# A change to a kernel

A Trainium2 kernel in Tile for eight cores. Each change is traced through the code before it is run; then its result is given, and at the end why.

## The inputs

From the reference program:

~~~python
D_MODEL = 1024
BATCH = 1
SEQ = 512
DEPTH = 2
D_FF = 2816
N_EVEN = (DEPTH + 1) // 2
N_ODD = DEPTH // 2
S5_WIDTH = D_MODEL // 2
S5_GROUP = 16
S5_GROUPS = S5_WIDTH // S5_GROUP
S5_STATE = 64
GLA_HEADS = 4
GLA_DK = D_MODEL // 4 // GLA_HEADS
GLA_DV = D_MODEL // 2 // GLA_HEADS
GLA_RANK = 16
GLA_GATE_NORM = 16.0
RET_HEADS = 8
RET_DK = D_MODEL // RET_HEADS
RET_DV = 2 * D_MODEL // RET_HEADS
ROPE_BASE = 10000.0
CHUNK = 64
EPS = 1e-6
AB_IN = S5_WIDTH + 2 * GLA_HEADS * GLA_DK + 2 * GLA_HEADS * GLA_DV + 2 * GLA_RANK
AB_OUT = S5_WIDTH + GLA_HEADS * GLA_DV
RET_IN = 2 * RET_HEADS * RET_DK + 2 * RET_HEADS * RET_DV
RET_OUT = RET_HEADS * RET_DV
kernel_name = 'hybrid_s5_gla_retention_macaron_encoder'
_first_inputs = setup_float32
_narrow_inputs = setup_float32
~~~

The reference program's inputs, by name, type and shape, before any split over the cores:

~~~text
x: bfloat16 [1, 512, 1024]
ffn1_norm: bfloat16 [2, 1024]
ffn1_w1: bfloat16 [2, 1024, 5632]
ffn1_w2: bfloat16 [2, 2816, 1024]
mix_norm: bfloat16 [2, 1024]
ffn2_norm: bfloat16 [2, 1024]
ffn2_w1: bfloat16 [2, 1024, 5632]
ffn2_w2: bfloat16 [2, 2816, 1024]
ab_w_in: bfloat16 [1, 1024, 2080]
s5_lambda_re: bfloat16 [1, 2, 32, 64]
s5_lambda_im: bfloat16 [1, 2, 32, 64]
s5_b_re: bfloat16 [1, 2, 32, 64, 16]
s5_b_im: bfloat16 [1, 2, 32, 64, 16]
s5_c_re: bfloat16 [1, 2, 32, 16, 64]
s5_c_im: bfloat16 [1, 2, 32, 16, 64]
s5_log_dt: bfloat16 [1, 2, 32]
s5_d: bfloat16 [1, 512]
s5_w_glu: bfloat16 [1, 512, 512]
gla_w_gk: bfloat16 [1, 2, 16, 256]
gla_b_gk: bfloat16 [1, 2, 256]
gla_norm: bfloat16 [1, 512]
ab_w_out: bfloat16 [1, 1024, 1024]
ret_w_in: bfloat16 [1, 1024, 6144]
ret_norm: bfloat16 [1, 2048]
ret_w_out: bfloat16 [1, 2048, 1024]
final_norm: bfloat16 [1024]
~~~

## The kernel

This version passes the check below. Parts that the changes do not touch are left out, as marked.

~~~python
import math
import numpy as np
import ml_dtypes
from concourse import mybir
import concourse.bass as bass
BF = mybir.dt.bfloat16
F32 = mybir.dt.float32
I32 = mybir.dt.int32
ACT = mybir.ActivationFunctionType
OP = mybir.AluOpType
GROUPS = [list(range(8))]
EPS = 1e-6
MAGIC = 12582912.0
TWO_PI = 6.283185
DFF = 352
PUMP = 360
_dbg = None
def input_shard_spec():
    r = ("core_a", "core_b", "hbm")
    return {
        "ffn1_w2": (None, r, None), "ffn2_w2": (None, r, None),
        "s5_lambda_re": (None, None, r, None), "s5_lambda_im": (None, None, r, None),
        "s5_b_re": (None, None, r, None, None), "s5_b_im": (None, None, r, None, None),
        "s5_c_re": (None, None, r, None, None), "s5_c_im": (None, None, r, None, None),
        "s5_log_dt": (None, None, r), "s5_d": (None, r),
        "gla_norm": (None, r), "ret_norm": (None, r), "ret_w_out": (None, r, None),
    }
def _tables():
# ... lines 29 to 49 left out
    kk = np.tile(np.concatenate([np.arange(9), 8 * np.arange(64)])[None], (128, 1))
# ... lines 51 to 64 left out
    t["decay"] = bf(np.concatenate(dm, 0))
    return t
def kernel(tc, ins, outs):
    nc = tc.nc
    pid = nc.partition_id()
    V, S, T = nc.vector, nc.scalar, nc.tensor
    tabs = {k: nc.inline_tensor(v, name="tab_" + k) for k, v in _tables().items()}
    out = outs[0]
    with tc.sbuf_pool(name="cst", bufs=1) as cst, tc.sbuf_pool(name="wk", bufs=2) as wk, \
# ... lines 74 to 76 left out
        def P(shape, dt=F32):
            return pmm.tile(shape, dt, name="mm")
        def Q(shape, dt=F32):
            return psm.tile(shape, dt, name="sm")
        def ld(dst, src, eng=None):
            (eng or nc.sync).dma_start(out=dst, in_=src)
        xin = cst.tile([64, 1024], BF, name="xin")
        for hf in range(2):
            ld(xin[hf * 32:(hf + 1) * 32, :], ins["x"][0, bass.ds(pid * 32 + hf * 256, 32), :])
        ident = cst.tile([128, 128], BF, name="ident")
        ld(ident[:], tabs["ident"][:, :], S)
        grow = cst.tile([56, 128], BF, name="grow")
        ld(grow[0:16, :], ins["ffn1_norm"][:, :].rearrange("l (c p) -> (l c) p", p=128), S)
        ldt = cst.tile([128, 2, 2], BF, name="ldt")
        for q in range(2):
            ld(ldt[q * 64:(q + 1) * 64, :, :],
               ins["s5_log_dt"][0, :, :].rearrange("d (gp q) -> q d gp", q=2)[q].partition_broadcast(64), S)
        lam = []
        for nm in ("s5_lambda_re", "s5_lambda_im"):
            r = cst.tile([128, 2, 2], BF, name=nm)
            ld(r[:], ins[nm][0, :, :, :].rearrange("d (gp q) n -> (q n) d gp", q=2), S)
            lam.append(r)
        for nm, off in (("mix_norm", 16), ("ffn2_norm", 32)):
            ld(grow[off:off + 16, :], ins[nm][:, :].rearrange("l (c p) -> (l c) p", p=128), S)
        ld(grow[48:56, :], ins["final_norm"][:].rearrange("(c p) -> c p", p=128), S)
        pieces = []
        def later(dst, src):
            n = 2
            for d in dst.shape:
                n *= d
            pieces.append((dst, src, n))
        def pump(kb, gate=None):
            left = kb * 1024
            while pieces and left > 0:
                dst, src, n = pieces.pop(0)
                dma = nc.sync.dma_start(out=dst, in_=src)
                if gate is not None:
                    tc.add_manual_dep(dma.ins, gate.ins.name,
                                      mybir.DependencyInfo(mybir.DependencyClass.Sync, mybir.DependencyReason.DATA),
                                      reason="pace loads")
                left -= n
        def need(*tiles):
            names = {t.tensor.name if hasattr(t, "tensor") else t[:].tensor.name for t in tiles}
            while any(p[0].tensor.name in names for p in pieces):
                pump(1)
        def tile_ffn(i):
            return (cst.tile([128, 8, 704], BF, name="w1_%d" % i, tag="w1", bufs=2),
                    cst.tile([128, 3, 1024], BF, name="w2_%d" % i, tag="w2", bufs=2))
        def load_ffn(i, w1, w2, l, step=4):
            a, b = tile_ffn(i)
            for k in range(0, 8, step):
                for h in range(2):
                    later(a[:, k:k + step, h * DFF:(h + 1) * DFF],
                          w1[l, k * 128:(k + step) * 128, bass.ds(pid * DFF + h * 2816, DFF)].rearrange("(k p) f -> p k f", p=128))
            for k in range(2):
                later(b[:, k, :], w2[l, k * 128:k * 128 + 128, :])
            later(b[0:96, 2, :], w2[l, 256:352, :])
            return a, b
        ffw = [load_ffn(0, ins["ffn1_w1"], ins["ffn1_w2"], 0, 8)]
        pump(1400)
        def const(nm, shape, dt):
            r = cst.tile(shape, dt, name="c_" + nm)
            later(r[:], tabs[nm][:, :].rearrange("p (a b) -> p a b", a=shape[1]) if len(shape) == 3 else tabs[nm][:, :])
            return r
        kk = const("kk", [128, 73], F32)
        bmat = []
        for nm in ("s5_b_re", "s5_b_im"):
            r = cst.tile([128, 2, 2, 16], BF, name=nm)
# ... lines 145 to 148 left out
        for nm in ("s5_c_re", "s5_c_im"):
            r = cst.tile([16, 2, 4, 64], BF, name=nm)
# ... lines 151 to 153 left out
        dsk = cst.tile([16, 4], BF, name="dsk")
# ... lines 155 to 158 left out
        wa = cst.tile([128, 8, 416], BF, name="wa")
        for c0, n, off in ((0, 64, pid * 64), (64, 32, 2048), (96, 64, pid * 64 + 1536), (160, 64, h0 * 64 + 512),
                           (224, 64, h0 * 64 + 768), (288, 64, pid * 64 + 1024), (352, 64, h0 * 256 - pid * 64 + 1088)):
            src = win[0, :, off:off + n] if isinstance(off, int) else win[0, :, bass.ds(off, n)]
            later(wa[:, :, c0:c0 + n], src.rearrange("(k p) f -> p k f", p=128))
        wgk = cst.tile([128, 128], BF, name="wgk")
        nc.gpsimd.memset(wgk[:], 0.0)
        bgk = cst.tile([128, 1], BF, name="bgk")
# ... lines 167 to 169 left out
        gnr = cst.tile([64, 1], BF, name="gnr")
# ... lines 171 to 174 left out
        wglu = cst.tile([128, 8, 512], BF, name="wglu", tag="bigB")
        wab = cst.tile([128, 8, 1024], BF, name="wab", tag="bigA")
# ... lines 177 to 179 left out
        for lo, off in ((0, 512), (64, 0)):
# ... lines 181 to 186 left out
        dec = cst.tile([128, 4, 512], BF, name="dec")
        later(dec[:], tabs["decay"][bass.ds(pid * 128, 128), :].rearrange("p (a b) -> p a b", a=4))
        rnr = cst.tile([128, 2], BF, name="rnr")
        later(rnr[:], ins["ret_norm"][0, :].rearrange("(k p) -> p k", p=128))
        ffw.append(load_ffn(2, ins["ffn1_w1"], ins["ffn1_w2"], 1, 4))
        wr = cst.tile([128, 8, 768], BF, name="wr", tag="bigA")
        for c0, n, off in ((0, 128, pid * 128), (128, 128, pid * 128 + 1024), (256, 256, pid * 256 + 2048),
                           (512, 256, pid * 256 + 4096)):
            later(wr[:, :, c0:c0 + n], ins["ret_w_in"][0, :, bass.ds(off, n)].rearrange("(k p) f -> p k f", p=128))
        wro = cst.tile([128, 2, 1024], BF, name="wro", tag="bigB")
        for k in range(2):
            later(wro[:, k, :], ins["ret_w_out"][0, k * 128:k * 128 + 128, :])
        ffw.append(load_ffn(3, ins["ffn2_w1"], ins["ffn2_w2"], 1, 4))
        ones = cst.tile([128, 128], BF, name="ones")
        V.memset(ones[:], 1.0 / 1024)
        xT = cst.tile([128, 2, 8, 32], F32, name="xT")
# ... lines 203 to 205 left out
        for hf in range(2):
            V.tensor_copy(xT[:, hf], xps[:, :, hf * 32:(hf + 1) * 32])
        gps = Q([128, 56], BF)
        T.transpose(gps[:], grow[:], ident[0:56, 0:56])
        gain = cst.tile([128, 56], F32, name="gain")
        V.tensor_copy(gain[:], gps[:])
        eps = cst.tile([128, 1], F32, name="eps")
        V.memset(eps[:], EPS)
        one11 = cst.tile([1, 1], F32, name="one11")
        V.memset(one11[:], 1.0)
        def rsqrt(E, src, p, n, scale, tag):
            m = wk.tile([p, n], F32, name="rq_m" + tag)
            y = wk.tile([p, n], F32, name="rq_y" + tag)
            t = wk.tile([p, n], F32, name="rq_t" + tag)
            V.tensor_scalar(m[:], src, scale, EPS, OP.mult, OP.add)
            E.tensor_scalar(y[:].bitcast(I32), m[:].bitcast(I32), -0.5, 1595932665.0, OP.mult, OP.add)
            for a, b in ((-0.703952253, 1.6819141), (-0.5, 1.5)):
                E.tensor_tensor(t[:], y[:], y[:], OP.mult)
                if E is V:
                    V.scalar_tensor_tensor(t[:], t[:], a, m[:], OP.mult, OP.mult)
                    V.scalar_tensor_tensor(y[:], t[:], b, y[:], OP.add, OP.mult)
                else:
                    E.tensor_tensor(t[:], t[:], m[:], OP.mult)
                    E.tensor_scalar(t[:], t[:], a, b, OP.mult, OP.add)
                    E.tensor_tensor(y[:], t[:], y[:], OP.mult)
            return y
        r_own = [cst.tile([128, 32], F32, name="r_own%d" % hf) for hf in range(2)]
        def bcast(dst, src, stream, before=None, **kw):
            with tc.collective(replica_groups=GROUPS, shared_outs=[dst], sems=1, stream=stream) as cc:
                if before:
                    before()
                (r,) = cc.sems
                inc = cc.remote_dma_broadcast_einops(dst, src, remote_sem=r, **kw)
                cc.wait_inc(r, inc, acquire=[dst])
        dbg = (lambda i: _dbg("x%d" % i, xT[:].rearrange("p h c t -> p h (c t)"))) if _dbg else (lambda i: None)
        def chain(hf, gi, update):
            h = wk.tile([128, 8, 32], BF, name="hn%d" % hf, bufs=1)
            ev = wk.tile([128, 8, 8, 32], BF, name="ev%d" % hf, bufs=1)
            rg = wk.tile([128, 8, 32], F32, name="rg%d" % hf, bufs=1)
            evs[hf], rgs[hf] = ev, rg
            sq = wk.tile([128, 256], BF, name="sq")
            def before():
                update()
                if hf == 1 and gi:
                    dbg({2: 0, 4: 1, 1: 2, 3: 3, 5: 4}[gi])
                V.tensor_tensor(h[:], xT[:, hf], gain[:, gi * 8:gi * 8 + 8].unsqueeze(2).to_broadcast([128, 8, 32]), OP.mult)
                S.activation(sq[:], xT[:, hf].rearrange("p c t -> p (c t)"), ACT.Square)
            bcast(ev[:], h[:], "AB"[hf], before, repeat="R p c t -> S p c R t")
            yield
            ms = Q([128, 32])
            for c in range(8):
                T.matmul(ms[:], ones[:], sq[:, c * 32:(c + 1) * 32], start=c == 0, stop=c == 7)
            def stats():
                r = rsqrt(nc.gpsimd, ms[:], 128, 32, 1.0, "n")
                nc.gpsimd.tensor_copy(r_own[hf][:], r[:])
            bcast(rg[:], r_own[hf][:], "rA" if hf == 0 else "rB", stats, repeat="R p t -> S p R t")
            yield
        evs, rgs = [None, None], [None, None]
        rrow = lambda hf: rgs[hf][:].rearrange("p r t -> p (r t)")
        def scatter(hf, part):
            ss = wk.tile([128, 256], BF, name="ss%d" % hf, bufs=1)
            with tc.collective(replica_groups=GROUPS, shared_outs=[ss[:]], shared_ins=[part], sems=1, stream="AB"[hf]) as cc:
                (r,) = cc.sems
                inc = cc.remote_dma_broadcast_einops(ss[:], part, remote_sem=r, reduce="R p S f -> S p f", op=OP.add)
                cc.wait_inc(r, inc, acquire=[ss[:]], acquire_for_writing=[part])
            return ss
        def project_out(hf, w, kts, rhs, evac):
            part = wk.tile([128, 8, 8, 32], BF, name="part%d" % hf, bufs=1)
            last = len(kts) - 1
            pss = {}
            def mm(mp, u, kt):
                if mp not in pss:
                    pss[mp] = P([128, 2, 256])
                m = mp * 2 + u
                T.matmul(pss[mp][:, u, :], w[0:kts[kt], kt, m * 128:(m + 1) * 128], rhs[0:kts[kt], kt, :],
                         start=kt == 0, stop=kt == last)
            for mp in range(4):
                if mp == 0:
                    for m_ in (0, 1):
                        for kt in range(last):
                            mm(m_, 0, kt)
                for kt in range(last if mp < 2 else 0, last + 1):
                    mm(mp, 0, kt)
                for kt in range(last + 1):
                    mm(mp, 1, kt)
                evac(mp, part[:, :, mp * 2:mp * 2 + 2, :].rearrange("p s m t -> p m s t"),
                     pss[mp][:].rearrange("p m (s t) -> p m s t", s=8))
                yield
            sss[hf] = scatter(hf, part[:].rearrange("p s m t -> p s (m t)"))
        sss = [None, None]
        def ffn(hf, w):
            w1, w2 = w
            need(w1, w2)
            ev, rr = evs[hf], rrow(hf)
            hid = wk.tile([128, 3, 256], BF, name="hid%d" % hf, bufs=1)
            for mt, mn in enumerate((128, 128, 96)):
                ps = P([128, 2, 256])
                for u in range(2):
                    for c in range(8):
                        T.matmul(ps[0:mn, u, :], w1[:, c, u * DFF + mt * 128:u * DFF + mt * 128 + mn],
                                 ev[:, c, :, :], start=c == 0, stop=c == 7)
                tg = wk.tile([128, 256], F32, name="tg")
                V.tensor_tensor(tg[0:mn], ps[0:mn, 0, :], rr[0:mn], OP.mult)
                sg = wk.tile([128, 256], F32, name="sg")
                S.activation(sg[0:mn], tg[0:mn], ACT.Silu)
                g = V.tensor_tensor(hid[0:mn, mt, :], sg[0:mn], ps[0:mn, 1, :], OP.mult)
                pump(PUMP, g)
                yield
            def evac(mp, dst, src):
                for u in range(2):
                    if mp % 2 and u:
                        V.tensor_copy(dst[:, u], src[:, u])
                    else:
                        S.activation(dst[:, u], src[:, u], ACT.Copy)
            yield from project_out(hf, w2, (128, 128, 96), hid, evac)
        def upd_ffn(hf):
            def f():
                t = wk.tile([128, 8, 32], F32, name="xupd")
                ss = sss[hf][:].rearrange("p (c t) -> p c t", t=32)
                V.scalar_tensor_tensor(t[:], ss, 0.5, r_own[hf][:].unsqueeze(1).to_broadcast([128, 8, 32]), OP.mult, OP.mult)
                V.tensor_tensor(xT[:, hf], xT[:, hf], t[:], OP.add)
            return f
        def upd_ret(hf):
            def f():
                V.tensor_tensor(xT[:, hf], xT[:, hf], sss[hf][:].rearrange("p (c t) -> p c t", t=32), OP.add)
            return f
        def run(g, *others):
            n = 0
            for _ in g:
                for k, o in others:
                    if n >= k:
                        next(o, None)
                n += 1
        def drain(*gs):
            for g in gs:
                for _ in g:
                    pass
        pt = {}
        def s5_prepare():
            need(kk)
            f = lambda nm, shape, dt=F32: one.tile(shape, dt, name="s5_" + nm)
            dt_ = f("dt", [128, 4])
            fl = lambda t: t[:].rearrange("p a b -> p (a b)")
            S.activation(dt_[:], fl(ldt), ACT.Exp)
            lr = f("lr", [128, 4])
            V.tensor_scalar(lr[:], fl(lam[0]), -1e-4, None, OP.min)
            li = f("li", [128, 4])
            V.tensor_copy(li[:], fl(lam[1]))
            zr = f("zr", [128, 4])
            V.tensor_tensor(zr[:], lr[:], dt_[:], OP.mult)
            kz = f("kz", [128, 4, 9])
            V.tensor_tensor(kz[:], zr[:].unsqueeze(2).to_broadcast([128, 4, 9]),
                            kk[:, 0:9].unsqueeze(1).to_broadcast([128, 4, 9]), OP.mult)
            mag = f("mag", [128, 4, 9])
            S.activation(mag[:], kz[:], ACT.Exp)
            yield
            zi = f("zi", [128, 4])
            V.tensor_tensor(zi[:], li[:], dt_[:], OP.mult)
            def frac(dst, src, n):
                rr = one.tile(list(src.shape), F32, name="s5_fr%d" % n, tag="s5_fr%d" % min(n, 1))
                V.tensor_scalar(rr[:], src, MAGIC, MAGIC, OP.add, OP.subtract)
                V.tensor_tensor(dst, src, rr[:], OP.subtract)
            u0 = f("u0", [128, 4])
            V.tensor_scalar(u0[:], zi[:], 1.0 / (2 * math.pi), None, OP.mult)
            u = f("u", [128, 4])
            frac(u[:], u0[:], 0)
            ph = one.tile([128, 4, 73], F32, name="s5_ph", tag="s5_ph")
            V.tensor_tensor(ph[:], u[:].unsqueeze(2).to_broadcast([128, 4, 73]),
                            kk[:].unsqueeze(1).to_broadcast([128, 4, 73]), OP.mult)
            fs = one.tile([128, 2, 4, 73], F32, name="s5_fs", tag="s5_fs")
            frac(fs[:, 1], ph[:], 1)
            V.tensor_scalar(ph[:], ph[:], 0.25, None, OP.add)
            frac(fs[:, 0], ph[:], 2)
            cs = f("cs", [128, 2, 4, 73])
            S.activation(cs[:], fs[:], ACT.Sin, scale=TWO_PI)
            sh = f("sh", [128, 4])
            S.activation(sh[:], u[:], ACT.Sin, scale=TWO_PI / 2)
            th = f("th", [128, 4])
            S.activation(th[:], zr[:], ACT.Tanh, scale=0.5)
            yield
            pw = f("pw", [128, 2, 4, 9])
# ... lines 387 to 428 left out
            wv = one.tile([128, 4, 2, 8, 16], BF, name="s5_wv", tag="s5_wv")
# ... lines 430 to 444 left out
            WV = f("WV", [128, 4, 2, 128], BF)
# ... lines 446 to 460 left out
            CA = f("CA", [128, 4, 2, 9, 16], BF)
# ... lines 462 to 510 left out
            TG = f("TG", [128, 4, 128], BF)
# ... lines 512 to 517 left out
            SN = f("SN", [128, 2, 4, 64])
# ... lines 519 to 529 left out
        def s5_core(us, snd):
# ... lines 531 to 535 left out
            U = one.tile([128, 4, 64], BF, name="U")
# ... lines 537 to 548 left out
            f = lambda nm, shape, dt=F32: one.tile(shape, dt, name="s5c_" + nm)
            a = one.tile([128, 2, 4, 64], F32, name="s5c_a", tag="s5_wv")
            b = one.tile([128, 2, 4, 64], F32, name="s5c_b", tag="s5_ph")
# ... lines 552 to 557 left out
            z = one.tile([128, 2, 4, 64], F32, name="s5c_z", tag="s5_fs")
# ... lines 559 to 568 left out
            Y = one.tile([128, 4, 64], BF, name="Y")
# ... lines 570 to 592 left out
        def ab_proj(hf, o, ops):
            ev, rr = evs[hf], rrow(hf)
            cs_ = slice(hf * 256, hf * 256 + 256)
            t_ps = P([128, 2, 256])
            for u, (c0, n) in enumerate(((0, 96), (96, 64))):
                for c in range(8):
                    T.matmul(t_ps[0:n, u, :], wa[:, c, c0:c0 + n], ev[:, c, :, :], start=c == 0, stop=c == 7)
            qk_ps = P([128, 256])
            for c in range(8):
                T.matmul(qk_ps[:], wa[:, c, 160:288], ev[:, c, :, :], start=c == 0, stop=c == 7)
            v_ps = P([128, 2, 128])
            for u in range(2):
                for c in range(8):
                    T.matmul(v_ps[:, u, :], ev[:, c, u * 4:u * 4 + 4, :].rearrange("p r t -> p (r t)"), wa[:, c, 288:416],
                             start=c == 0, stop=c == 7)
            yield
            V.tensor_tensor(o["us"][:, cs_], t_ps[0:96, 0, :], rr[0:96], OP.mult)
            ogs = one.tile([64, 256], F32, name="ogs%d" % hf)
            V.tensor_tensor(ogs[:], t_ps[0:64, 1, :], rr[0:64], OP.mult)
            S.activation(o["sog"][:, cs_], ogs[:], ACT.Silu)
            z_ps = P([128, 256])
            T.matmul(z_ps[:], wgk[64:96, :], o["us"][64:96, cs_], start=True, stop=True)
            rt_ps = Q([128, 2])
            for u in range(2):
                T.matmul(rt_ps[:, u:u + 1], rr[0:1, u * 128:(u + 1) * 128], one11[:], start=True, stop=True)
            rt = one.tile([128, 2], F32, name="rt%d" % hf)
            V.tensor_copy(rt[:], rt_ps[:])
            qk = one.tile([128, 2, 256], F32, name="qk%d" % hf, tag="qk%d" % hf)
            for u in range(2):
                for d in range(2):
                    V.tensor_tensor(qk[d * 64:d * 64 + 64, u, :], qk_ps[u * 64:u * 64 + 64, :], rr[u * 64:u * 64 + 64], OP.mult)
            for u in range(2):
                V.tensor_scalar(o["v"][:, hf * 2 + u, :], v_ps[:, u, :], rt[:, u:u + 1], None, OP.mult)
            for u in range(2):
                r = slice(u * 64, u * 64 + 64)
                V.tensor_copy(o["vz"][r, u, hf * 2:hf * 2 + 2, :], o["v"][r, hf * 2:hf * 2 + 2, :])
            ops["z"], ops["qk"] = z_ps, qk
            yield
        def ab_half(hf, o, ops):
            cs_ = slice(hf * 256, hf * 256 + 256)
            z_ps, qk = ops["z"], ops["qk"]
            sp = one.tile([128, 256], F32, name="sp", tag="sp")
            rl = one.tile([128, 256], F32, name="rl")
            S.activation(sp[:], z_ps[:], ACT.Abs, bias=o["bgk"][:])
            S.activation(rl[:], z_ps[:], ACT.Relu, bias=o["nbg"][:], scale=-1.0)
            S.activation(sp[:], sp[:], ACT.Exp, scale=-1.0)
            S.activation(sp[:], sp[:], ACT.Ln, bias=1.0)
            V.tensor_tensor(sp[:], sp[:], rl[:], OP.add)
            Pc = one.tile([128, 256], F32, name="Pc%d" % hf)
            V.tensor_tensor_scan(Pc[0:64, :], scan0[0:64, 0:256], sp[0:64, :], 0.0, OP.mult, OP.add)
            V.tensor_tensor_scan(Pc[64:128, ::-1], scan0[64:128, 255::-1], sp[64:128, ::-1], 0.0, OP.mult, OP.add)
            yield
            E = one.tile([128, 2, 256], F32, name="E%d" % hf, tag="E%d" % hf)
            S.activation(E[:, 1, :], Pc[:], ACT.Exp, scale=1.0 / 16)
            S.activation(E[:, 0, :], Pc[:], ACT.Exp, scale=-1.0 / 16)
            V.tensor_tensor(o["ki"][:, cs_], qk[:, 1, :], E[:, 1, :], OP.mult)
            for d in range(2):
                r = slice(d * 64, d * 64 + 64)
                V.scalar_tensor_tensor(o["qd"][r, d, cs_], qk[r, 0, :], 0.125, E[r, 0, :], OP.mult, OP.mult)
            dc = o["dc"]
            S.activation(dc[0:64, hf * 4:hf * 4 + 4], Pc[0:64, 63::64], ACT.Exp, scale=-1.0 / 16)
            S.activation(dc[64:128, 4 - hf * 4:8 - hf * 4], Pc[64:128, 192::-64], ACT.Exp, scale=-1.0 / 16)
            yield
            kt_ps = P([128, 2, 128], BF)
            for u in range(2):
                T.transpose(kt_ps[:, u, :], o["ki"][:, hf * 256 + u * 128:hf * 256 + (u + 1) * 128], ident[:])
            kit = one.tile([128, 2, 128], BF, name="kit%d" % hf)
            S.activation(kit[:], kt_ps[:], ACT.Copy)
            s_ps = P([128, 2, 2, 128])
            for u in range(2):
                us_ = slice(hf * 256 + u * 128, hf * 256 + (u + 1) * 128)
                for d in range(2):
                    T.matmul(s_ps[:, d, u, :], o["ki"][:, us_], o["qd"][:, d, us_], start=True, stop=True)
            g = V.tensor_tensor(o["sm"][:, hf], s_ps[:], masks[:].unsqueeze(2).to_broadcast([128, 2, 2, 128]), OP.mult)
            pump(1600, g)
            yield
            for c in range(hf * 4, hf * 4 + 4):
                u = (c // 2) % 2
                for d in range(2):
                    n = c if d == 0 else 7 - c
                    T.matmul(o["kv"][n // 4][d * 64:d * 64 + 64, n % 4, :], kit[:, u, d * 64:d * 64 + 64],
                             o["vz"][:, c % 2, c // 2, :], start=True, stop=True)
            yield
        def ab_state(o, snd):
            U = one.tile([128, 8, 128], F32, name="Ust", tag="Ust")
            Tb = one.tile([128, 8, 128], BF, name="Tb", tag="Tb")
            o_ps = P([128, 512])
            for tt in range(4):
                for d in range(2):
                    T.matmul(o_ps[:, tt * 128:(tt + 1) * 128], o["v"][:, tt, :], o["sm"][:, tt // 2, d, tt % 2, :],
                             start=tt == 0 and d == 0, stop=False, skip_group_check=True)
            for n in range(7):
                kv = o["kv"][n // 4][:, n % 4, :]
                if n == 0:
                    V.tensor_copy(U[:, 0, :], kv)
                else:
                    V.scalar_tensor_tensor(U[:, n, :], U[:, n - 1, :], o["dc"][:, n - 1:n], kv, OP.mult, OP.add)
                S.activation(Tb[:, n + 1, :], U[:, n, :], ACT.Copy, scale=o["dc"][:, n:n + 1])
                if n % 2:
                    yield
# ... lines 693 to 699 left out
            sq = one.tile([128, 512], BF, name="gsq", tag="sp")
            S.activation(sq[:], o_ps[:], ACT.Square)
            gg = one.tile([64, 512], F32, name="gg", tag="qk1")
# ... lines 703 to 705 left out
            ln = one.tile([64, 512], F32, name="gln", tag="E0")
# ... lines 707 to 714 left out
        def ab_consts():
            need(wa, wgk, bgk, gnr, zout, masks, scan0)
            o = {
                "us": one.tile([96, 512], BF, name="us"), "sog": one.tile([64, 512], F32, name="sog"),
                "v": one.tile([128, 4, 128], BF, name="v_sb"), "ki": one.tile([128, 512], BF, name="ki"),
                "qd": one.tile([128, 2, 512], BF, name="qd"), "vz": one.tile([128, 2, 4, 128], BF, name="vz"), "dc": one.tile([128, 8], F32, name="dc"),
                "sm": one.tile([128, 2, 2, 2, 128], BF, name="sm"),
            }
            nc.gpsimd.memset(o["qd"][:], 0.0)
            nc.gpsimd.memset(o["vz"][:], 0.0)
            for nm, src, n, k in (("bgk", bgk, 128, 1.0), ("nbg", bgk, 128, -1.0), ("gn", gnr, 64, 1.0)):
                o[nm] = one.tile([n, 1], F32, name="c_" + nm)
                nc.gpsimd.tensor_scalar(o[nm][:], src[:], k, None, OP.mult)
            return o
        def mixer_ab(pend, prep):
            o = ab_consts()
            A, B = {}, {}
            snd = one.tile([128, 8, 2, 32], BF, name="snd")
            g = ab_proj(0, o, A)
            next(g)
            drain(g)
            drain(pend)
            gA = ab_half(0, o, A)
            next(gA)
            drain(prep)
            need(wglu, wab)
            g = ab_proj(1, o, B)
            next(g)
            next(gA)
            drain(g)
            gS = s5_core(o["us"][0:64, :], snd)
            next(gS)
            o["kv"] = [P([128, 4, 128]) for _ in range(2)]
            next(gA)
            gB = ab_half(1, o, B)
            next(gB)
            next(gS)
            drain(gA)
            next(gB)
            next(gS)
            next(gB)
            next(gS)
            drain(gB)
            run(ab_state(o, snd), (0, gS))
            drain(gS)
            rcv = one.tile([128, 8, 64], BF, name="rcv")
            bcast(rcv[:], snd[:].rearrange("p s h t -> p s (h t)"), "A", rearrange="R p S f -> S p R f")
            gl_ps = P([128, 8, 64])
            for rp in range(8):
                for r in range(8):
                    T.matmul(gl_ps[64:128, rp, :], wglu[64:128, r, rp * 64:(rp + 1) * 64], rcv[64:128, r, :],
                             start=r == 0, stop=r == 7)
            th = one.tile([128, 8, 64], F32, name="gth", tag="qk0")
            S.activation(th[64:128], gl_ps[64:128], ACT.Tanh, scale=0.5)
            rc2 = one.tile([128, 8, 64], BF, name="rc2")
            V.tensor_scalar(rc2[0:64], rcv[0:64], 2.0, None, OP.mult)
            V.scalar_tensor_tensor(rc2[64:128], th[64:128], 1.0, rcv[64:128], OP.add, OP.mult)
            xo = P([128, 8, 64])
            for m in range(8):
                for r in range(8):
                    T.matmul(xo[:, m, :], wab[:, r, m * 128:(m + 1) * 128], rc2[:, r, :], start=r == 0, stop=r == 7)
            def upd(hf):
                return lambda: V.scalar_tensor_tensor(xT[:, hf], xo[:, :, hf * 32:(hf + 1) * 32], 0.5, xT[:, hf], OP.mult, OP.add)
            return upd
        def mixer_ret(pend):
            need(wr, wro, cosT, sinT, dec, rnr)
            qk = one.tile([128, 2, 512], BF, name="qkr", tag="Tb")
            v_sb = one.tile([128, 4, 256], BF, name="rv", tag="E0")
            sog = one.tile([128, 2, 2, 256], BF, name="rsog", tag="E1")
            stb = one.tile([128, 4, 512], BF, name="rst", tag="Ust")
            rn = one.tile([128, 2], F32, name="rn")
            nc.gpsimd.tensor_copy(rn[:], rnr[:])
            def proj(hf):
                cs_ = slice(hf * 256, (hf + 1) * 256)
# ... lines 789 to 798 left out
                cr = one.tile([128, 2, 256], F32, name="csr", tag="s5_wv")
                V.tensor_tensor(cr[:, 0, :], cosT[:, cs_], rr, OP.mult)
                V.tensor_tensor(cr[:, 1, :], sinT[:, cs_], rr, OP.mult)
                a = one.tile([128, 2, 256], F32, name="rota", tag="s5_ph")
                b = one.tile([128, 2, 256], F32, name="rotb", tag="s5_fs")
                bc = lambda i, r: cr[r, i, :].unsqueeze(1).to_broadcast([r.stop - r.start, 2, 256])
                V.tensor_tensor(a[:], ps[:], bc(0, slice(0, 128)), OP.mult)
                lo, hi = slice(0, 64), slice(64, 128)
                V.tensor_tensor(b[lo], ps[hi], bc(1, hi), OP.mult)
                V.tensor_tensor(b[hi], ps[lo], bc(1, lo), OP.mult)
                V.tensor_tensor(qk[:, :, cs_], a[:], b[:], OP.add)
                yield
                rt_ps = Q([128, 2])
                for u in range(2):
                    T.matmul(rt_ps[:, u:u + 1], rr[0:1, u * 128:(u + 1) * 128], one11[:], start=True, stop=True)
                rt = wk.tile([128, 2], F32, name="rrt")
                V.tensor_copy(rt[:], rt_ps[:])
                tg = one.tile([128, 2, 256], F32, name="rtg", tag="qk0")
                V.tensor_tensor(tg[:], og[:], rr.unsqueeze(1).to_broadcast([128, 2, 256]), OP.mult)
                S.activation(sog[:, hf], tg[:], ACT.Silu)
                pv = P([128, 2, 256])
                for u in range(2):
                    for c in range(8):
                        T.matmul(pv[:, u, :], ev[:, c, u * 4:u * 4 + 4, :].rearrange("p r t -> p (r t)"), wr[:, c, 256:512],
                                 start=c == 0, stop=c == 7)
                    g = S.activation(v_sb[:, hf * 2 + u, :], pv[:, u, :], ACT.Copy, scale=rt[:, u:u + 1])
                    pump(PUMP, g)
                yield
            def scores(jt, i0, i1):
                sps = P([128, i1 - i0])
                T.matmul(sps[:], qk[:, 1, jt * 128:(jt + 1) * 128], qk[:, 0, i0:i1], start=True, stop=True)
                V.tensor_tensor(stb[:, jt, i0:i1], sps[:], dec[:, jt, i0:i1], OP.mult)
            gA, gB = proj(0), proj(1)
            next(gA)
            next(gA)
            drain(pend)
            scores(0, 0, 256)
            scores(1, 0, 256)
# ... lines 837 to 840 left out
            def out(hf):
# ... lines 842 to 846 left out
                sq = wk.tile([128, 2, 256], BF, name="rsq", bufs=1)
                S.activation(sq[:], ops[:], ACT.Square)
                oT = wk.tile([128, 2, 256], BF, name="roT", bufs=1)
# ... lines 850 to 853 left out
                for vt in range(2):
                    T.matmul(ms[:], ones[:], sq[:, vt, :], start=vt == 0, stop=vt == 1)
                rr = wk.tile([128, 256], F32, name="rrr", bufs=1)
                S.activation(rr[:], ms[:], ACT.Ln, scale=4.0, bias=eps[:])
                S.activation(rr[:], rr[:], ACT.Exp, scale=-0.5)
                def evac(mp, dst, src):
                    for u in range(2):
                        V.tensor_tensor(dst[:, u], src[:, u], rr[:].rearrange("p (s t) -> p s t", t=32), OP.mult)
                yield from project_out(hf, wro, (128, 128), oT, evac)
            oA, oB = out(0), out(1)
# ... lines 864 to 866 left out
            drain(oA)
            cA = chain(0, 5, upd_ret(0))
            drain(oB)
            drain(cA)
        AT = 2
        def chains(gi, upd):
            for hf in range(2):
                c = chain(hf, gi, upd(hf))
                next(c)
                yield c
        prep = s5_prepare()
        c0, c1 = chain(0, 0, lambda: None), chain(1, 0, lambda: None)
        next(c0)
        next(c1)
        next(prep)
        drain(c0, c1)
        next(prep)
        next(prep)
        def pair(i, gi, pend=None, extra=None):
            o = [(0, extra)] if extra else []
            run(ffn(0, ffw[i]), *([(AT, pend)] if pend else []), *o)
            if pend:
                drain(pend)
            if gi is None:
                return
            cA = chain(0, gi, upd_ffn(0))
            run(ffn(1, ffw[i]), (AT, cA), *o)
            drain(cA)
            return chain(1, gi, upd_ffn(1))
        pend = pair(0, 2, None, prep)
        upd = mixer_ab(pend, prep)
        cs = [chain(hf, 4, upd(hf)) for hf in range(2)]
        next(cs[0])
        next(cs[1])
        drain(*cs)
        pend = pair(1, 1)
        pend = pair(2, 3, pend)
        mixer_ret(pend)
        pend = chain(1, 5, upd_ret(1))
        def final(hf):
            upd_ffn(hf)()
            sq = wk.tile([128, 256], BF, name="sq")
            S.activation(sq[:], xT[:, hf].rearrange("p c t -> p (c t)"), ACT.Square)
            h = wk.tile([128, 8, 32], BF, name="hn%d" % hf, bufs=1)
            V.tensor_tensor(h[:], xT[:, hf], gain[:, 48:56].unsqueeze(2).to_broadcast([128, 8, 32]), OP.mult)
            ms = Q([32, 1])
            for c in range(8):
                T.matmul(ms[:], sq[:, c * 32:(c + 1) * 32], ones[:, 0:1], start=c == 0, stop=c == 7)
            fp = Q([32, 1024], BF)
            for c in range(8):
                T.transpose(fp[:, c * 128:(c + 1) * 128], h[:, c, :], ident[:])
            r = rsqrt(V, ms[:], 32, 1, 1.0, "f")
            fs = wk.tile([32, 1024], BF, name="fs", bufs=1)
            V.tensor_scalar(fs[:], fp[:], r[:], None, OP.mult)
            fin = wk.tile([32, 8, 1024], BF, name="fin", bufs=1)
            bcast(fin[:], fs[:], "AB"[hf], repeat="R p f -> S p R f")
            nc.sync.dma_start(out=out[0, hf * 256:(hf + 1) * 256, :].rearrange("(r p) d -> p r d", p=32), in_=fin[:])
            yield
        run(ffn(0, ffw[3]), (AT, pend))
        drain(pend)
        run(ffn(1, ffw[3]), (AT + 1, final(0)))
        drain(final(1))
        dbg(5)
~~~

## The check

Each version is built for the chip and then run in the instruction-level simulator with its race detector on. The run must end, and the outputs must be finite and agree with the reference within bounds. A version can fail by a data race, a semaphore race, a deadlock, NaN or inf, wrong values, a read of memory that it has not written, or a refusal by the build. The simulator fills memory that was never written with NaN and refuses most reads of bytes that still belong to an earlier tile. Tile gives a tile its slot at its first write; tiles of one tag take their slots in the order in which the code first writes them, while other ready work may be reordered; a deadlock over slots is found when the kernel is built.

## Change 1, to the kernel above

~~~diff
--- before.py
+++ after.py
@@ -87,6 +87,9 @@
         ld(ident[:], tabs["ident"][:, :], S)
         grow = cst.tile([56, 128], BF, name="grow")
         ld(grow[0:16, :], ins["ffn1_norm"][:, :].rearrange("l (c p) -> (l c) p", p=128), S)
+        for nm, off in (("mix_norm", 16), ("ffn2_norm", 32)):
+            ld(grow[off:off + 16, :], ins[nm][:, :].rearrange("l (c p) -> (l c) p", p=128), S)
+        ld(grow[48:56, :], ins["final_norm"][:].rearrange("(c p) -> c p", p=128), S)
         ldt = cst.tile([128, 2, 2], BF, name="ldt")
         for q in range(2):
             ld(ldt[q * 64:(q + 1) * 64, :, :],
@@ -96,9 +99,6 @@
             r = cst.tile([128, 2, 2], BF, name=nm)
             ld(r[:], ins[nm][0, :, :, :].rearrange("d (gp q) n -> (q n) d gp", q=2), S)
             lam.append(r)
-        for nm, off in (("mix_norm", 16), ("ffn2_norm", 32)):
-            ld(grow[off:off + 16, :], ins[nm][:, :].rearrange("l (c p) -> (l c) p", p=128), S)
-        ld(grow[48:56, :], ins["final_norm"][:].rearrange("(c p) -> c p", p=128), S)
         pieces = []
         def later(dst, src):
             n = 2
@@ -213,22 +213,17 @@
         V.memset(eps[:], EPS)
         one11 = cst.tile([1, 1], F32, name="one11")
         V.memset(one11[:], 1.0)
-        def rsqrt(E, src, p, n, scale, tag):
-            m = wk.tile([p, n], F32, name="rq_m" + tag)
-            y = wk.tile([p, n], F32, name="rq_y" + tag)
-            t = wk.tile([p, n], F32, name="rq_t" + tag)
+        def rsqrt(E, dst, src, scale, tag):
+            sh = list(dst.shape)
+            m = wk.tile(sh, F32, name="rq_m" + tag)
+            y = wk.tile(sh, F32, name="rq_y" + tag)
+            t = wk.tile(sh, F32, name="rq_t" + tag)
             V.tensor_scalar(m[:], src, scale, EPS, OP.mult, OP.add)
             E.tensor_scalar(y[:].bitcast(I32), m[:].bitcast(I32), -0.5, 1595932665.0, OP.mult, OP.add)
-            for a, b in ((-0.703952253, 1.6819141), (-0.5, 1.5)):
+            for a, b, d in ((-0.703952253, 1.6819141, y[:]), (-0.5, 1.5, dst)):
                 E.tensor_tensor(t[:], y[:], y[:], OP.mult)
-                if E is V:
-                    V.scalar_tensor_tensor(t[:], t[:], a, m[:], OP.mult, OP.mult)
-                    V.scalar_tensor_tensor(y[:], t[:], b, y[:], OP.add, OP.mult)
-                else:
-                    E.tensor_tensor(t[:], t[:], m[:], OP.mult)
-                    E.tensor_scalar(t[:], t[:], a, b, OP.mult, OP.add)
-                    E.tensor_tensor(y[:], t[:], y[:], OP.mult)
-            return y
+                E.scalar_tensor_tensor(t[:], t[:], a, m[:], OP.mult, OP.mult)
+                E.scalar_tensor_tensor(d, t[:], b, y[:], OP.add, OP.mult)
         r_own = [cst.tile([128, 32], F32, name="r_own%d" % hf) for hf in range(2)]
         def bcast(dst, src, stream, before=None, **kw):
             with tc.collective(replica_groups=GROUPS, shared_outs=[dst], sems=1, stream=stream) as cc:
@@ -238,7 +233,7 @@
                 inc = cc.remote_dma_broadcast_einops(dst, src, remote_sem=r, **kw)
                 cc.wait_inc(r, inc, acquire=[dst])
         dbg = (lambda i: _dbg("x%d" % i, xT[:].rearrange("p h c t -> p h (c t)"))) if _dbg else (lambda i: None)
-        def chain(hf, gi, update):
+        def chain(hf, gi, update, E=nc.gpsimd):
             h = wk.tile([128, 8, 32], BF, name="hn%d" % hf, bufs=1)
             ev = wk.tile([128, 8, 8, 32], BF, name="ev%d" % hf, bufs=1)
             rg = wk.tile([128, 8, 32], F32, name="rg%d" % hf, bufs=1)
@@ -256,8 +251,7 @@
             for c in range(8):
                 T.matmul(ms[:], ones[:], sq[:, c * 32:(c + 1) * 32], start=c == 0, stop=c == 7)
             def stats():
-                r = rsqrt(nc.gpsimd, ms[:], 128, 32, 1.0, "n")
-                nc.gpsimd.tensor_copy(r_own[hf][:], r[:])
+                rsqrt(E, r_own[hf][:], ms[:], 1.0, "n")
             bcast(rg[:], r_own[hf][:], "rA" if hf == 0 else "rB", stats, repeat="R p t -> S p R t")
             yield
         evs, rgs = [None, None], [None, None]
@@ -358,6 +352,8 @@
                             kk[:, 0:9].unsqueeze(1).to_broadcast([128, 4, 9]), OP.mult)
             mag = f("mag", [128, 4, 9])
             S.activation(mag[:], kz[:], ACT.Exp)
+            warm = f("warm", [128, 4])
+            S.activation(warm[:], zr[:], ACT.Silu)
             yield
             zi = f("zi", [128, 4])
             V.tensor_tensor(zi[:], li[:], dt_[:], OP.mult)
@@ -875,7 +871,7 @@
                 next(c)
                 yield c
         prep = s5_prepare()
-        c0, c1 = chain(0, 0, lambda: None), chain(1, 0, lambda: None)
+        c0, c1 = chain(0, 0, lambda: None, V), chain(1, 0, lambda: None, V)
         next(c0)
         next(c1)
         next(prep)
@@ -895,7 +891,7 @@
             return chain(1, gi, upd_ffn(1))
         pend = pair(0, 2, None, prep)
         upd = mixer_ab(pend, prep)
-        cs = [chain(hf, 4, upd(hf)) for hf in range(2)]
+        cs = [chain(hf, 4, upd(hf), V) for hf in range(2)]
         next(cs[0])
         next(cs[1])
         drain(*cs)
@@ -915,7 +911,8 @@
             fp = Q([32, 1024], BF)
             for c in range(8):
                 T.transpose(fp[:, c * 128:(c + 1) * 128], h[:, c, :], ident[:])
-            r = rsqrt(V, ms[:], 32, 1, 1.0, "f")
+            r = wk.tile([32, 1], F32, name="rfin")
+            rsqrt(V, r[:], ms[:], 1.0, "f")
             fs = wk.tile([32, 1024], BF, name="fs", bufs=1)
             V.tensor_scalar(fs[:], fp[:], r[:], None, OP.mult)
             fin = wk.tile([32, 8, 1024], BF, name="fin", bufs=1)
~~~

### Trace

1. The hunks, in order.
 - The loads of `mix_norm`, `ffn2_norm` and `final_norm` into `grow` rows 16:32, 32:48 and 48:56 move ahead of `ldt` and `lam`, on the same queue `S`.
 - `rsqrt` takes `dst` instead of `p, n`, and sizes `rq_m`, `rq_y` and `rq_t` from `dst.shape`. The last write goes to `dst`. The `if E is V` split disappears, and both engines now issue `E.scalar_tensor_tensor`.
 - `chain` gets `E=nc.gpsimd` as a default. `stats` writes `r_own[hf][:]` directly.
 - `s5_prepare` gains the tile `warm` [128, 4] and a Silu of `zr`.
 - The chains for gi 0 and gi 4 pass `V`.
 - `final` gains the tile `rfin` [32, 1] in `wk`, passed as `dst`.

2. Does the moved load leave a `grow` row unwritten or doubly written? Rows 0:16 come from `ffn1_norm`. Offset 16 gives 16:32, offset 32 gives 32:48, and then 48:56 follows. Depth 2 times 8 chunks gives 16 rows per norm, and 8 for the final one, so 56 in all. `T.transpose(gps[:], grow[:], ident[0:56, 0:56])` comes later in the code and depends on all four DMAs. `ldt` and `lam` are still loaded before `s5_prepare` reads them. Closed.

3. Are the shapes in `rsqrt` right? For `stats`, `dst` is `r_own[hf][:]`, [128, 32], and `src` is `ms[:]`, [128, 32]. For `final`, `dst` is `r[:]`, [32, 1], and `ms` is [32, 1]. The tags "n" and "f" keep the two shapes apart, as before. Both call sites are changed to the new signature: `rsqrt(E, r_own[hf][:], ms[:], 1.0, "n")` and `rsqrt(V, r[:], ms[:], 1.0, "f")`. No old-form call is among the printed lines. Closed for the printed part.

4. Trips of the Newton loop.
 - Trip 0: a = -0.703952253, b = 1.6819141, d = `y[:]`. Then t = y·y, t = (t·a)·m, and y = (t + b)·y.
 - Trip 1: a = -0.5, b = 1.5, d = `dst`. Then t = y·y from the new y, t = (t·a)·m, and dst = (t + b)·y.
 
 The removed gpsimd form computed t·m, then t·a + b, then t·y. The algebra is the same and only rounding differs. Its `tensor_copy` to `r_own` is replaced by the direct write. In trip 0 the output overlays in1 exactly, element for element. Two SBUF inputs rule out the split-half modes, since one-source operation is required for them. The values are sound.

5. Is `dst` written too early? `r_own[hf]` is read by `upd_ffn(hf)` inside `before()` of the same chain, in its first stage. The write happens in the second stage, after the `yield`. The previous chain's broadcast also reads `r_own[hf]`. The old version already overwrote this same tile at this same place with `nc.gpsimd.tensor_copy(r_own[hf][:], r[:])`. The dependency now falls on the last `scalar_tensor_tensor`, with the same output access pattern, and Tile tracks reads and writes by access history. Moving the writer to Vector in four chains changes only which engine waits. No unordered pair appears.

6. Which engine touches PSUM? `ms` is PSUM, and GpSimd has no PSUM port. The only read of `src` is `V.tensor_scalar(m[:], src, scale, EPS, ...)`, still on Vector for either `E`. Every later operand of `E` is `m`, `y`, `t` or `dst`, all SBUF. The PSUM rule is kept.

7. Is each instruction legal for the engine that now gets it? With `E = V`: `tensor_scalar` on the I32 bitcast and `scalar_tensor_tensor` were both already issued on Vector by `rsqrt(V, ...)` in `final`. All operands start at partition 0, so the different-quadrant condition for two SBUF inputs does not arise.

8. With `E = nc.gpsimd` the question is different. The removed lines read `if E is V: V.scalar_tensor_tensor(...)`, and otherwise `E.tensor_tensor`, `E.tensor_scalar`, `E.tensor_tensor`. The passing kernel thus spent three GpSimd instructions where Vector needed two, once per trip, on a path that the whole chain waits for. Every printed `scalar_tensor_tensor` is on `V`. The printed GpSimd work is `memset`, `tensor_copy`, `tensor_scalar` and `tensor_tensor`. The Trainium skill, in its Vector engine page, names `scalar_tensor_tensor` among the forms whose start partitions the back end compares. Its GPSIMD page shows `tensor_tensor` and copies, and does not say that the cores implement the fused two-operator form with two tensor inputs. Nothing closes this suspicion, and the deliberate split points to a form that the Pool engine does not accept.

9. Is that form reached in the build? `pair(0, 2, None, prep)` calls `chain(0, gi, upd_ffn(0))` without an engine, so `E` is the default `nc.gpsimd`. Its second stage runs `stats`, and trip 0 issues `nc.gpsimd.scalar_tensor_tensor(t[:], t[:], -0.703952253, m[:], OP.mult, OP.mult)`. The chains for gi 1, 3 and 5 do the same. No branch avoids it. If the form is illegal on Pool, the build stops there, before any simulation.

10. `warm`: `S.activation(warm[:], zr[:], ACT.Silu)` reads `zr`, written by `V.tensor_tensor(zr[:], lr[:], dt_[:], OP.mult)` a few lines earlier. The name `s5_warm` is new and appears on no other printed tile. Nobody reads it, so its value cannot reach an output. It takes 16 bytes per partition before padding. For a finite `zr` Silu is finite. Closed.

11. `rfin`: it is written by the last step of `rsqrt` before `V.tensor_scalar(fs[:], fp[:], r[:], None, OP.mult)` reads it. It is F32 [32, 1] and legal as a pointer scalar. It adds two small slots in `wk`. The total cannot be formed with lines left out, and the growth is small.

12. Can Vector in `stats` deadlock with the collective? The body needs `ms`, made by matmuls from `sq` and `ones`, both produced before. `before()` already ran Vector work in the same kind of collective body, and `stats` already had the Vector `tensor_scalar`. For gi 4, `xo` is read by `upd` in stage one, before `Q([128, 32])` is taken for `ms`, from another tag. No cycle is formed.

13. Weighing. Moved loads, shapes, arithmetic, the `r_own` order, PSUM access, `warm` and `rfin` all hold on the printed lines. What stays open is `scalar_tensor_tensor` on GpSimd, issued unconditionally from the first chain of gi 2. It would be certain on every schedule and met at build time. The forecast is a refusal by the build, with a real chance of a pass if the Pool engine does take the fused form.

Verdict before the run: the build refuses it (chance of passing: 38 in 100).

### Result

The version was refused by the build.

~~~text
ValueError: I-634: Engine Pool is invalid for TensorScalarPtr instruction. Must be DVE. A scalar_tensor_tensor runs only on the Vector engine (DVE), and the compiler refuses the program. Use nc.vector.scalar_tensor_tensor
~~~

## Trying a fix

Step 9 of the trace already found it: the default `E=nc.gpsimd` makes `stats` issue `E.scalar_tensor_tensor` on Pool, first in the gi 2 chain. The message's Engine Pool and TensorScalarPtr are that call. The GpSimd branch must return, with its last product written to `d`.

~~~diff
--- before.py
+++ after.py
@@ -223,6 +223,11 @@
             for a, b, d in ((-0.703952253, 1.6819141, y[:]), (-0.5, 1.5, dst)):
                 E.tensor_tensor(t[:], y[:], y[:], OP.mult)
-                E.scalar_tensor_tensor(t[:], t[:], a, m[:], OP.mult, OP.mult)
-                E.scalar_tensor_tensor(d, t[:], b, y[:], OP.add, OP.mult)
+                if E is V:
+                    V.scalar_tensor_tensor(t[:], t[:], a, m[:], OP.mult, OP.mult)
+                    V.scalar_tensor_tensor(d, t[:], b, y[:], OP.add, OP.mult)
+                else:
+                    E.tensor_tensor(t[:], t[:], m[:], OP.mult)
+                    E.tensor_scalar(t[:], t[:], a, b, OP.mult, OP.add)
+                    E.tensor_tensor(d, t[:], y[:], OP.mult)
         r_own = [cst.tile([128, 32], F32, name="r_own%d" % hf) for hf in range(2)]
         def bcast(dst, src, stream, before=None, **kw):
~~~

GpSimd again gets only `tensor_tensor` and `tensor_scalar`, which the passing kernel gave it, and Vector keeps the fused form. Both branches end in `d`, so `r_own` and `rfin` are still written directly. The patch adds no tile. What remains is a second fault that the refusal hid: the space for `warm` and `rfin`, or the four chains moved to Vector. Both look small. Chance of passing: 92 in 100.

The patched version passed the check.

The run confirms that restoring the split cures the fault: GpSimd no longer gets the fused form and the build goes through. The patched version was not run on a chip. It gives up one form for both engines and keeps the direct write to `d`. The printed code shows no other place to mend.

## Why change 1 failed

The rule that decides comes from the message: the build takes a `scalar_tensor_tensor` on the Vector engine alone. It does not name the call site. Before the change the `if E is V` guard in `rsqrt` kept the fused form on Vector and gave GpSimd `tensor_tensor`, `tensor_scalar`, `tensor_tensor`, so the `nc.gpsimd` that `stats` always passed was harmless; `chain` had no engine parameter yet.

On a chip. The build refuses this version, so no program exists and nothing reaches a chip.

The trace in hindsight. Steps 8 and 9 decided it and hold: one read the removed engine split as a sign, the other found no branch around the default engine. Step 8 inferred the rule from that split and from the engines of the printed calls; the refusal settled its doubt. The recounts agree: three GpSimd instructions per trip against two on Vector (after the `tensor_tensor` that squares `y`, which both share), four chains moved to Vector, 56 `grow` rows and 16 bytes for `warm`. The patched version keeps the moved loads, the direct write, `warm`, `rfin` and the chains on Vector, and it passed the check. That agrees with what steps 2 to 7 and 10 to 12 closed, though no run tested any of these parts alone.

To carry over. When a change folds an `if E is V` split into one form issued on a variable engine, check every instruction of that form against each engine the callers and the default can pass. `scalar_tensor_tensor` is accepted on Vector only.
